# A change to a kernel

A Trainium2 kernel in Tile for eight cores. Each change is traced through the code before it is run; then its result is given, and at the end why.

## The inputs

From the reference program:

~~~python
D_MODEL = 1024
BATCH = 1
SEQ = 512
DEPTH = 1
DEC_BATCH = 1
DEC_SEQ = 512
PAST_LEN = 128
GRID_W = 64
QBLK = 128
D_PLE = 256
EPS = 1e-6
H_A = 4
DH_A = 64
W_A = H_A * 2 * DH_A
H_B = 8
KV_B = 2
REP_B = H_B // KV_B
DH_B = 64
W_B = H_B * DH_B
ROPE_THETA = 10000.0
H_C = 8
DH_C = 64
W_C = H_C * DH_C
NA_ROWS = 8
NA_COLS = 16
T5_BUCKETS = 32
T5_MAX_DIST = 128
IN_SIZES = (
    2 * H_A * DH_A, 2 * H_A * DH_A, W_A, W_A,
    W_B, KV_B * DH_B, KV_B * DH_B, W_B,
    W_C, W_C, W_C, W_C,
    3 * D_MODEL,
)
IN_W = sum(IN_SIZES)
kernel_name = "hybrid_diff_gqa_natten_encoder"
_drawn_inputs = setup_float32
def setup_float32(seed: int = 0) -> dict:
    key = jax.random.key(0)
    ks = jax.random.split(key, 20)
    f32 = jnp.float32
    def nrm(k, shape, scale):
        return jax.random.normal(k, shape, f32) * scale
    return {
        "x_prompt": nrm(ks[0], (BATCH, SEQ, D_MODEL), 1.0),
        "x_sample": nrm(ks[1], (DEC_BATCH, DEC_SEQ, D_MODEL), 1.0),
        "p_prompt": nrm(ks[2], (DEPTH, BATCH, SEQ, D_PLE), 1.0),
        "p_sample": nrm(ks[3], (DEPTH, DEC_BATCH, DEC_SEQ, D_PLE), 1.0),
        "t5_table": nrm(ks[4], (T5_BUCKETS, 2 * H_A), 0.2),
        "pre_norm_g": 1.0 + nrm(ks[5], (DEPTH, D_MODEL), 0.1),
        "w_in": nrm(ks[6], (DEPTH, D_MODEL, IN_W), D_MODEL ** -0.5),
        "lambda_qk": nrm(ks[7], (DEPTH, 4, DH_A), 0.1),
        "subln_g": 1.0 + nrm(ks[8], (DEPTH, 2 * DH_A), 0.1),
        "q_norm_g": 1.0 + nrm(ks[9], (DEPTH, DH_B), 0.1),
        "k_norm_g": 1.0 + nrm(ks[10], (DEPTH, DH_B), 0.1),
        "na_rpb": nrm(ks[11], (DEPTH, H_C, 2 * NA_ROWS - 1, 2 * NA_COLS - 1), 0.2),
        "w_branch_a": nrm(ks[12], (DEPTH, W_A, D_MODEL), W_A ** -0.5),
        "w_branch_b": nrm(ks[13], (DEPTH, W_B, D_MODEL), W_B ** -0.5),
        "w_branch_c": nrm(ks[14], (DEPTH, W_C, D_MODEL), W_C ** -0.5),
        "w_out": nrm(ks[15], (DEPTH, D_MODEL, D_MODEL), D_MODEL ** -0.5),
        "post_norm_g": 1.0 + nrm(ks[16], (DEPTH, D_MODEL), 0.1),
        "w_ple_proj": nrm(ks[17], (DEPTH, D_PLE, D_MODEL), D_PLE ** -0.5),
        "w_ple_gate": nrm(ks[18], (DEPTH, D_MODEL, D_MODEL), D_MODEL ** -0.5),
    }
def setup_float32(seed=0):
    import zlib
    import numpy as np
    out = dict(_drawn_inputs(seed))
    spreads = {}
    factors = {'q_norm_g': 8.0, 'k_norm_g': 8.0, 'na_rpb': 3.795}
    for name, (base, spread) in spreads.items():
        noise = np.random.default_rng([zlib.crc32(name.encode()), seed]).standard_normal(out[name].shape)
        drawn = base * np.exp(spread * noise) if base else spread * noise
        out[name] = __import__('jax').numpy.asarray(drawn.astype(out[name].dtype))
    for name, factor in factors.items():
        out[name] = (out[name] * factor).astype(out[name].dtype)
    return out
def setup_inputs():
    return {k: jnp.asarray(v).astype(jnp.bfloat16) for k, v in setup_float32(0).items()}
~~~

## The kernel

This version passes the check below.

~~~python
import math
import numpy as np
import concourse.bass as bass
from concourse import mybir
from concourse.kernels.custom_comms.operand import DstId, remote_transfer
from concourse.libnrt import PhysicalAddress, get_dma_mask_from_physical, logical_to_physical_core_id
BF = mybir.dt.bfloat16
F32 = mybir.dt.float32
ACTF = mybir.ActivationFunctionType
ALU = mybir.AluOpType
AX = mybir.AxisListType
GROUPS = [list(range(8))]
ENGINES = {
    mybir.EngineType.SP, mybir.EngineType.Pool, mybir.EngineType.PE, mybir.EngineType.DVE, mybir.EngineType.Activation,
}
EPS = 1e-6
NEG = -1e30
def input_shard_spec():
    return {}
def _t5_onehot():
    rel = np.arange(-511, 512)
    nb, max_exact = 16, 8
    ret = np.where(rel > 0, nb, 0)
    n = np.abs(rel)
    nf = np.maximum(n, 1).astype(np.float32)
    large = max_exact + (
        np.log(nf / np.float32(max_exact)) / np.float32(math.log(128 / max_exact)) * np.float32(nb - max_exact)
    ).astype(np.int32)
    large = np.minimum(large, nb - 1)
    bucket = ret + np.where(n < max_exact, n, large)
    oh = np.zeros((32, 1024), np.float32)
    oh[bucket, np.arange(1023)] = 1.0
    return oh
def _rope():
    t = np.arange(512)
    row, col = (t // 64).astype(np.float32), (t % 64).astype(np.float32)
    inv = np.float32(10000.0) ** (-np.arange(16, dtype=np.float32) / np.float32(16))
    ang = np.stack([row[:, None] * inv, col[:, None] * inv], axis=1)
    ang = np.stack([ang, ang], axis=2)
    cos, sin = np.cos(ang), np.sin(ang).copy()
    sin[:, :, 0, :] *= -1.0
    return cos.reshape(512, 64), sin.reshape(512, 64)
LINES = 8
def _route_to_rank0(arm):
    rank = arm.logical % 8
    node = arm.node_id_4 & 1
    first = arm.logical - rank
    target = logical_to_physical_core_id(first, node, trn_type="TRN2")
    legal = get_dma_mask_from_physical(arm.pa.phys, target)
    use = [e for e in range(16) if legal >> e & 1][-LINES:]
    assert len(use) == LINES and target // 8 == arm.pa.phys // 8
    return rank, PhysicalAddress.from_phys(target), sum(1 << e for e in use)
def _np_bf16(a):
    return np.asarray(a).astype(mybir.dt.np(BF))
def kernel(tc, ins, outs):
    nc = tc.nc
    xp, xs = ins["x_prompt"], ins["x_sample"]
    w_in = ins["w_in"]
    pid = nc.partition_id()
    s = pid % 2
    j = pid // 2
    kvg = pid // 4
    ident_d = nc.inline_tensor(_np_bf16(np.eye(128)), name="c_ident")
    oh_d = nc.inline_tensor(_np_bf16(_t5_onehot()), name="c_onehot")
    cos, sin = _rope()
    rope_np = np.stack([cos, sin], axis=1).reshape(4, 128, 2, 64).transpose(1, 2, 0, 3)
    rope_d = nc.inline_tensor(np.ascontiguousarray(rope_np.astype(np.float32)), name="c_rope")
    qc = np.arange(64)
    sc = np.clip(qc - 8, 0, 48)
    ok = (qc[None, :] >= sc[:, None]) & (qc[None, :] < sc[:, None] + 16)
    cm = np.where(ok, 0.0, NEG)[::-1]
    cmask_d = nc.inline_tensor(_np_bf16(np.concatenate([cm, cm], 0)), name="c_cmask")
    scr_a = nc.dram_tensor("scr_a", [2, 1024], BF)
    scr_c = nc.dram_tensor("scr_c", [2, 576], BF)
    zpad_d = nc.inline_tensor(_np_bf16(np.zeros((2, 48))), name="c_zpad")
    zpad2_d = nc.inline_tensor(_np_bf16(np.zeros((2, 63))), name="c_zpad2")
    with (
        tc.sbuf_pool(name="cst", bufs=1) as cp,
        tc.sbuf_pool(name="wrk", bufs=2) as wk,
        tc.psum_pool(name="ps", bufs=2) as ps,
    ):
        warm = cp.tile([128, 1], F32, name="warm")
        nc.vector.memset(warm[:], 0.0)
        nc.scalar.activation(warm[:], warm[:], ACTF.Exp)
        ident = cp.tile([128, 128], BF, name="ident")
        nc.scalar.dma_start(out=ident[:], in_=ident_d[:, :])
        xt = cp.tile([128, 4, 1024], BF, name="xt", tag="s0")
        x_parts = [slice(0, 1), slice(1, 2), slice(2, 4)]
        x_loads = [
            [
                nc.sync.dma_start(
                    out=xt[:, r, :],
                    in_=src[0, r.start * 128:r.stop * 128, :].rearrange("(a p) d -> p a d", p=128), cond=cond,
                ).ins
                for r in x_parts
            ]
            for src, cond in ((xp, s == 0), (xs, s != 0))
        ]
        for first, second in zip(*x_loads):
            tc.declare_no_dep(second, first, reason="only one of the two runs")
        def reads_x(ins, rb):
            for loads in x_loads:
                tc.add_manual_dep(
                    ins, loads[min(rb, 2)].name,
                    mybir.DependencyInfo(mybir.DependencyClass.Sync, mybir.DependencyReason.DATA),
                )
        t5t = cp.tile([32, 2], BF, name="t5t")
        oh = cp.tile([32, 1024], BF, name="oh", tag="thg")
        preg = cp.tile([128, 8], BF, name="preg")
        gq = cp.tile([128, 4, 64], BF, name="gq")
        rope = cp.tile([128, 2, 4, 64], F32, name="rope", tag="mT")
        cmask = cp.tile([128, 64], BF, name="cmask")
        lam_in = cp.tile([128, 4, 64], BF, name="lam_in")
        sgc = cp.tile([128, 1], BF, name="sgc")
        fb = cp.tile([128, 2, 16, 64], BF, name="fb")
        v = cp.tile([128, 4, 5, 66], BF, name="v")
        identf = cp.tile([128, 128], F32, name="identf")
        nhalf = cp.tile([128, 16], F32, name="nhalf")
        preg32 = cp.tile([128, 8], F32, name="preg32")
        tz = cp.tile([128, 2, 896], BF, name="tz")
        relb = cp.tile([2, 1024], BF, name="relb", tag="mtile")
        tcols = [j * 128, 512 + j * 128, 3328 + j * 128, 3840 + j * 128, 1536 + j * 128, 2816 + j * 128, 4864 + j * 128]
        wTall = cp.tile([128, 8, 8, 128], BF, name="wTall", tag="s1")
        wT = [wTall[:, i] for i in range(7)]
        wV = cp.tile([128, 8, 512], BF, name="wV", tag="s2")
        xo = cp.tile([128, 1024], BF, name="xo")
        po = cp.tile([128, 256], BF, name="po")
        def wslice(col, n):
            return w_in[0, :, bass.ds(col, n)].rearrange("(k p) n -> p k n", p=128)
        def ldT(i):
            nc.sync.dma_start(out=wT[i], in_=wslice(tcols[i], 128))
        def rsqrt(out, in_, n):
            nc.gpsimd.tensor_tensor(out=out, in0=in_, in1=nhalf[:, 0:n], op=ALU.pow)
        ssq = cp.tile([128, 8], F32, name="ssq")
        rx = cp.tile([128, 8], F32, name="rx")
        hT = cp.tile([128, 8, 512], BF, name="hT", tag="s3")
        def row_factor(src, i, eng):
            junk = wk.tile([128, 1024], BF, name="junk")
            if eng:
                r = nc.scalar.activation(junk[:], src, ACTF.Square, accum_out=ssq[:, i:i + 1])
            else:
                r = nc.vector.tensor_tensor_reduce(
                    out=junk[:], in0=src, in1=src, scale=1.0, scalar=0.0, op0=ALU.mult, op1=ALU.add,
                    accum_out=ssq[:, i:i + 1],
                )
            if i < 4:
                reads_x(r.ins, i)
        def rsqrt_rows(a, b):
            nc.vector.tensor_scalar(
                out=ssq[:, a:b], in0=ssq[:, a:b], scalar1=1.0 / 1024, scalar2=EPS, op0=ALU.mult, op1=ALU.add
            )
            rsqrt(rx[:, a:b], ssq[:, a:b], b - a)
        flip = [0]
        def evac(out, in_):
            flip[0] ^= 1
            if flip[0]:
                nc.scalar.copy(out=out, in_=in_)
            else:
                nc.vector.tensor_copy(out=out, in_=in_)
        def x_block(rb, act):
            src, dst, rows = xt[:, rb, :], hT, slice(rb * 128, (rb + 1) * 128)
            for kg in range(2):
                tp = ps.tile([128, 4, 128], BF, name="tp0", tag=["tp", "S", "o", "pj"][rb], bufs=2)
                for k in range(4):
                    t = nc.tensor.transpose(tp[:, k, :], src[:, (kg * 4 + k) * 128:(kg * 4 + k + 1) * 128], ident[:])
                    reads_x(t.ins, rb)
                if kg and act:
                    for k in range(4):
                        nc.scalar.activation(
                            dst[:, 4 + k, rows], tp[:, k, :], ACTF.Copy, scale=preg32[:, 4 + k:5 + k]
                        )
                else:
                    nc.vector.tensor_tensor(
                        out=dst[:, kg * 4:kg * 4 + 4, rows], in0=tp[:],
                        in1=preg[:, kg * 4:kg * 4 + 4].unsqueeze(2).to_broadcast([128, 4, 128]), op=ALU.mult,
                    )
        RB = cp.tile([128, 512], F32, name="RB", tag="x1T")
        bqk = cp.tile([128, 4, 192], F32, name="bqk", tag="x1")
        bk, bq = bqk[:, :, 0:64], bqk[:, :, 64:192]
        def token_proj(rb, part):
            p = ps.tile([128, 512], F32, name="pj", bufs=2)
            c = part * 256
            for k in range(8):
                nc.tensor.matmul(
                    p[:, 0:256], lhsT=hT[:, k, rb * 128:(rb + 1) * 128], rhs=wV[:, k, c:c + 256],
                    start=(k == 0), stop=(k == 7),
                )
            if part == 0:
                nc.scalar.activation(bqk[:, rb, :], p[:, 64:256], ACTF.Copy, scale=rx[:, rb:rb + 1])
                nc.vector.tensor_scalar(
                    out=v[:, rb, 2, 0:64], in0=p[:, 0:64], scalar1=rx[:, rb:rb + 1], scalar2=None, op0=ALU.mult
                )
            else:
                pv4 = p[:, 0:256].rearrange("p (g d) -> p g d", d=64)
                nc.scalar.activation(v[:, rb, 0:2, 0:64], pv4[:, 0:2], ACTF.Copy, scale=rx[:, rb:rb + 1])
                nc.vector.tensor_scalar(
                    out=v[:, rb, 3:5, 0:64], in0=pv4[:, 2:4], scalar1=rx[:, rb:rb + 1], scalar2=None, op0=ALU.mult
                )
        def projT(i):
            p = ps.tile([128, 512], F32, name="pj", bufs=2)
            for k in range(8):
                nc.tensor.matmul(p[:], lhsT=wT[i][:, k, :], rhs=hT[:, k, :], start=(k == 0), stop=(k == 7))
            return p
        def proj_halves(i, then):
            p = ps.tile([128, 512], F32, name="pj", bufs=2)
            for k in range(8):
                nc.tensor.matmul(p[:], lhsT=wT[i][:, k, :], rhs=hT[:, k, :], start=(k == 0), stop=(k == 7))
                if k == 3:
                    yield
            then(p)
            yield
        def evac_qk(p, scale, name, rev=0):
            t = cp.tile([128, 512], BF, name=name)
            o, a, r = t[:], p[:], RB[:]
            if rev:
                o, a, r = (z.rearrange("p (a b) -> p a b", b=rev) for z in (o, a, r))
                o = o[:, :, ::-1]
            nc.vector.scalar_tensor_tensor(out=o, in0=a, scalar=scale, in1=r, op0=ALU.mult, op1=ALU.mult)
            return t
        ysend = [cp.tile([128, 512], BF, name=f"ysend{b}") for b in range(3)]
        yrecv = [cp.tile([128, 8, 64], BF, name=f"yrecv{b}") for b in range(3)]
        gT = [None] * 3
        def gate(b, p):
            gx = wk.tile([128, 512], BF, name="gx")
            nc.vector.tensor_tensor(out=gx[:], in0=p[:], in1=RB[:], op=ALU.mult)
            th = wk.tile([128, 512], BF, name="th")
            nc.scalar.activation(th[:], gx[:], ACTF.Tanh, scale=0.5)
            g = cp.tile([128, 512], BF, name=f"gT{b}")
            nc.vector.scalar_tensor_tensor(out=g[:], in0=th[:], scalar=1.0, in1=gx[:], op0=ALU.add, op1=ALU.mult)
            if b == 0:
                nc.vector.tensor_scalar(out=g[:], in0=g[:], scalar1=sg4[:], scalar2=None, op0=ALU.mult)
            gT[b] = g
        with tc.manual_schedule(engines=ENGINES):
            nc.vector.memset(nhalf[:], -0.5)
            with nc.allow_non_contiguous_dma(reason="small"):
                nc.gpsimd.dma_start(out=preg[:], in_=ins["pre_norm_g"][0, :].rearrange("(k p) -> p k", p=128))
                nc.gpsimd.dma_start(out=t5t[:], in_=ins["t5_table"][:, bass.ds(j * 2, 2)])
            nc.scalar.dma_start(out=oh[:], in_=oh_d[:, :])
            nc.gpsimd.dma_start(
                out=scr_c[:, 48:513],
                in_=ins["na_rpb"][0, bass.ds(j * 2, 2), :, :].rearrange("h a b -> h (a b)"),
            )
            nc.scalar.dma_start(out=scr_c[:, 0:48], in_=zpad_d[:, :])
            nc.gpsimd.dma_start(out=scr_c[:, 513:576], in_=zpad2_d[:, :])
            nc.scalar.dma_start(out=gq[:, 0, :], in_=ins["q_norm_g"][0, :].partition_broadcast(128))
            nc.gpsimd.dma_start(out=gq[:, 2, :], in_=ins["k_norm_g"][0, :].partition_broadcast(128))
            nc.gpsimd.dma_start(out=cmask[:], in_=cmask_d[:, :])
            nc.gpsimd.dma_start(out=lam_in[:], in_=ins["lambda_qk"][0, :, :].partition_broadcast(128))
            with nc.allow_non_contiguous_dma(reason="small"):
                nc.gpsimd.dma_start(out=sgc[:], in_=ins["subln_g"][0, :].unsqueeze(1))
            nc.gpsimd.tensor_copy(out=identf[:], in_=ident[:])
            for a in range(2):
                nc.gpsimd.memset(fb[:, :, 15 * a:15 * a + 1, :], 0.0)
            nc.gpsimd.memset(v[:, :, 0:2, 64:66], 1.0)
            nc.gpsimd.memset(v[:, :, 2:5, 64:66], 2.0)
            nc.sync.dma_start(out=wV[:, :, 64:128], in_=wslice(2560 + kvg * 64, 64))
            nc.sync.dma_start(out=wV[:, :, 128:256], in_=wslice(2048 + j * 128, 128))
            nc.sync.dma_start(out=wV[:, :, 0:64], in_=wslice(2688 + kvg * 64, 64))
            nc.sync.dma_start(out=rope[:], in_=rope_d[:, :, :, :])
            for a in range(2):
                for h in range(2):
                    nc.sync.dma_start(
                        out=fb[a * 64:(a + 1) * 64, h, a:a + 15, :],
                        in_=bass.AP(scr_c, h * 576, [[1, 64], [31, 15], [1, 64]]),
                    )
            ldT(0)
            ldT(1)
            nc.vector.tensor_copy(out=preg32[:], in_=preg[:])
            gsw = gq[:].rearrange("p (i c) (a h f) -> p i c a h f", c=2, a=2, h=2)
            for i in range(2):
                for hh in range(2):
                    nc.gpsimd.tensor_copy(out=gsw[:, i, 1, :, hh, :], in_=gsw[:, i, 0, :, 1 - hh, :])
            for rb in range(4):
                x_block(rb, rb < 3)
            row_factor(xt[:, 0, :], 0, False)
            row_factor(xt[:, 1, :], 1, True)
            rsqrt_rows(0, 2)
            row_factor(xt[:, 2, :], 2, True)
            row_factor(xt[:, 3, :], 3, False)
            rsqrt_rows(2, 4)
            tabq = cp.tile([128, 2, 4, 2, 64], F32, name="tabq", tag="wpe")
            tabk = cp.tile([128, 2, 4, 64], F32, name="tabk")
            for c in range(2):
                nc.gpsimd.tensor_tensor(
                    out=tabk[:, c], in0=rope[:, c], in1=gq[:, 2 + c, :].unsqueeze(1).to_broadcast([128, 4, 64]),
                    op=ALU.mult,
                )
                for h in range(2):
                    nc.vector.scalar_tensor_tensor(
                        out=tabq[:, c, :, h, :], in0=rope[:, c], scalar=0.125,
                        in1=gq[:, c, :].unsqueeze(1).to_broadcast([128, 4, 64]), op0=ALU.mult, op1=ALU.mult,
                    )
            sqk = cp.tile([128, 4, 3], F32, name="sqk")
            rqk = cp.tile([128, 4, 3], F32, name="rqk")
            sq = cp.tile([128, 4, 192], F32, name="sq", tag="pe")
            k32 = cp.tile([128, 4, 64], F32, name="k32", tag="rpk")
            k2 = cp.tile([128, 4, 64], F32, name="k2", tag="rp2")
            q32 = cp.tile([128, 4, 128], F32, name="q32", tag="wg5")
            q2 = cp.tile([128, 4, 128], F32, name="q2", tag="wg4")
            def rope_swap(eng, out, x, tab, rb):
                xv = x[:, rb].rearrange("p (g h f) -> p g h f", h=2, f=16)
                sv = tab[:, rb].rearrange("p (g h f) -> p g h f", h=2, f=16)
                tv = out[:, rb].rearrange("p (g h f) -> p g h f", h=2, f=16)
                for hh in range(2):
                    eng.tensor_tensor(out=tv[:, :, hh, :], in0=xv[:, :, 1 - hh, :], in1=sv[:, :, hh, :], op=ALU.mult)
            tq = [tabq[:, c].rearrange("p a h d -> p a (h d)") for c in range(2)]
            for rb in range(4):
                token_proj(rb, 0)
                nc.scalar.activation(sq[:, rb, :], bqk[:, rb, :], ACTF.Square)
                rope_swap(nc.gpsimd, k2, bk, tabk[:, 1], rb)
                nc.vector.reduce_sum(
                    out=sqk[:, rb, :], in_=sq[:, rb, :].rearrange("p (h d) -> p h d", d=64), axis=AX.X
                )
                rope_swap(nc.vector if rb % 2 else nc.gpsimd, q2, bq, tq[1], rb)
                if rb % 2:
                    sl = slice(rb - 1, rb + 1)
                    nc.vector.tensor_scalar(
                        out=sqk[:, sl], in0=sqk[:, sl], scalar1=1.0 / 64, scalar2=EPS, op0=ALU.mult, op1=ALU.add
                    )
                    rsqrt(
                        rqk[:, sl].rearrange("p a b -> p (a b)"), sqk[:, sl].rearrange("p a b -> p (a b)"), 6
                    )
                if rb == 1:
                    nc.vector.tensor_tensor(out=q32[:, 0:2], in0=bq[:, 0:2], in1=tq[0][:, 0:2], op=ALU.mult)
            nc.vector.tensor_tensor(out=k32[:], in0=bk, in1=tabk[:, 0], op=ALU.mult)
            nc.vector.tensor_tensor(out=k32[:], in0=k32[:], in1=k2[:], op=ALU.add)
            nc.vector.tensor_tensor(out=q32[:, 2:4], in0=bq[:, 2:4], in1=tq[0][:, 2:4], op=ALU.mult)
            nc.vector.tensor_tensor(out=q32[:], in0=q32[:], in1=q2[:], op=ALU.add)
            rps = ps.tile([128, 512], F32, name="pj", bufs=2)
            for rb in range(4):
                nc.tensor.matmul(
                    rps[:, rb * 128:(rb + 1) * 128], lhsT=rx[:, rb:rb + 1].to_broadcast([128, 128]), rhs=identf[:],
                    start=True, stop=True,
                )
            nc.scalar.copy(out=RB[:], in_=rps[:])
            relp = [ps.tile([2, 512], F32, name="S", bufs=2) for _ in range(2)]
            for c in range(2):
                nc.tensor.matmul(relp[c][:], lhsT=t5t[:], rhs=oh[:, c * 512:(c + 1) * 512], start=True, stop=True)
                nc.scalar.copy(out=relb[:, c * 512:(c + 1) * 512], in_=relp[c][:])
            nc.sync.dma_start(out=wV[:, :, 256:384], in_=wslice(1024 + j * 128, 128))
            nc.sync.dma_start(out=wV[:, :, 384:512], in_=wslice(4352 + j * 128, 128))
            ldT(5)
            ldT(4)
            nc.sync.dma_start(out=scr_a[:, :], in_=relb[:])
            pq = projT(0)
            pk = projT(1)
            kn = cp.tile([128, 4, 2, 64], BF, name="kn")
            nc.vector.tensor_tensor(out=k32[:], in0=k32[:], in1=rqk[:, :, 0:1].to_broadcast([128, 4, 64]), op=ALU.mult)
            nc.scalar.copy(out=kn[:, :, 0, :], in_=k32[:])
            qn = [cp.tile([128, 4, 2, 64], BF, name=f"qn{h}", tag=f"yo{h}") for h in range(2)]
            for h in range(2):
                for dd in range(2):
                    nc.vector.tensor_tensor(
                        out=qn[h][:, :, dd, :], in0=q32[:, :, h * 64:(h + 1) * 64],
                        in1=rqk[:, :, 1 + h:2 + h].to_broadcast([128, 4, 64]), op=ALU.mult,
                    )
                if h == 0:
                    nc.vector.tensor_tensor(out=kn[:, :, 1, :], in0=k32[:], in1=kn[:, :, 0, :], op=ALU.subtract)
            aqT = evac_qk(pq, 0.125, "aqT", 128)
            akT = evac_qk(pk, 1.0, "akT")
            def tok2T(src, name):
                tp = ps.tile([128, 4, 128], BF, name="tp", bufs=2)
                for rb in range(4):
                    nc.tensor.transpose(tp[:, rb, :], src[:, rb].rearrange("p h d -> p (h d)"), ident[:])
                t = cp.tile([128, 512], BF, name=name)
                nc.scalar.copy(out=t[:], in_=tp[:].rearrange("p a d -> p (a d)"))
                return t
            bkT = tok2T(kn, "bkT")
            bqT = [tok2T(qn[h], f"bqT{h}") for h in range(2)]
        tc.no_sync_barrier()
        wg = [cp.tile([128, 8, 512], BF, name=f"wg{c}", tag="s0" if c == 0 else f"wg{c}") for c in range(6)]
        wb = cp.tile([128, 12, 1024], BF, name="wb")
        with tc.manual_schedule(engines={mybir.EngineType.SP, mybir.EngineType.Pool}):
            for i in (2, 3, 6):
                ldT(i)
            for h, (xx, pp) in enumerate([(xp, ins["p_prompt"]), (xs, ins["p_sample"])]):
                nc.sync.dma_start(out=xo[h * 64:(h + 1) * 64, :], in_=xx[0, bass.ds(pid * 64, 64), :])
                nc.sync.dma_start(out=po[h * 64:(h + 1) * 64, :], in_=pp[0, 0, bass.ds(pid * 64, 64), :])
            nc.sync.dma_start(out=tz[:], in_=bass.AP(scr_a, 0, [[1, 128], [1024, 2], [1, 896]]))
            big = []
            def load(out, in_):
                big.append(nc.sync.dma_start(out=out, in_=in_).ins)
                if len(big) > 2:
                    tc.add_manual_dep(
                        big[-1], big[-3].name,
                        mybir.DependencyInfo(mybir.DependencyClass.Sync, mybir.DependencyReason.DATA),
                    )
            for c in (1, 2, 3, 4, 5, 0):
                load(wg[c][:], w_in[0, :, 5376 + c * 512:5376 + (c + 1) * 512].rearrange("(k p) n -> p k n", p=128))
            for b in (1, 0, 2):
                load(
                    wb[:, 4 * b:4 * b + 4, :],
                    ins[f"w_branch_{'abc'[b]}"][0, :, :].rearrange("(k p) n -> p k n", p=128),
                )
            lprod = cp.tile([128, 2, 64], F32, name="lprod")
            lamv = lam_in[:].rearrange("p (a b) d -> p a b d", a=2)
            nc.gpsimd.tensor_tensor(out=lprod[:], in0=lamv[:, :, 0, :], in1=lamv[:, :, 1, :], op=ALU.mult)
            lsum = cp.tile([128, 2], F32, name="lsum")
            nc.vector.reduce_sum(out=lsum[:], in_=lprod[:], axis=AX.X)
            lexp = cp.tile([128, 2], F32, name="lexp")
            nc.scalar.activation(lexp[:], lsum[:], ACTF.Exp)
            nlam = cp.tile([128, 1], F32, name="nlam")
            nc.vector.scalar_tensor_tensor(
                out=nlam[:], in0=lexp[:, 1:2], scalar=-0.2, in1=lexp[:, 0:1], op0=ALU.add, op1=ALU.subtract
            )
            sg4 = cp.tile([128, 1], F32, name="sg4")
            nc.vector.tensor_scalar(out=sg4[:], in0=sgc[:], scalar1=0.4, scalar2=None, op0=ALU.mult)
            for h in range(2):
                nc.gpsimd.tensor_tensor(
                    out=fb[:, h], in0=fb[:, h], in1=cmask[:].unsqueeze(1).to_broadcast([128, 16, 64]), op=ALU.add
                )
            def softmax(S, bias_ap, total=None):
                nmx = wk.tile([128, 1], F32, name="nmx", bufs=6)
                P = wk.tile([128, 512], BF, name="P", bufs=4)
                if bias_ap is not None:
                    t = wk.tile([128, 512], F32, name="t", tag="t", bufs=3)
                    nc.vector.tensor_tensor_reduce(
                        out=t[:], in0=S[:], in1=bias_ap, scale=-1.0, scalar=3.0e38, op0=ALU.add, op1=ALU.min,
                        accum_out=nmx[:],
                    )
                    nc.scalar.activation(P[:], t[:], ACTF.Exp, bias=nmx[:], scale=-1.0, accum_out=total)
                else:
                    nc.vector.tensor_reduce(out=nmx[:], in_=S[:], axis=AX.X, op=ALU.max, negate=True)
                    nc.scalar.activation(P[:], S[:], ACTF.Exp, bias=nmx[:], scale=1.0)
                return P
            def transposed(P):
                tp = ps.tile([128, 4, 128], BF, name="tp", bufs=2)
                for kb in range(4):
                    nc.tensor.transpose(tp[:, kb, :], P[:, kb * 128:(kb + 1) * 128], ident[:])
                PT = wk.tile([128, 4, 128], BF, name="PT", bufs=3)
                nc.vector.tensor_copy(out=PT[:], in_=tp[:])
                return PT
            def pv(PT, v, n):
                o = ps.tile([128, 512], F32, name="o", bufs=2)
                for kb in range(4):
                    nc.tensor.matmul(o[:, 0:n], lhsT=PT[:, kb, :], rhs=v(kb), start=(kb == 0), stop=(kb == 3))
                return o
            def finish(b, qb, yn):
                rev = [128, 128, 64][b]
                def rows(ap):
                    ap = ap.rearrange("p (a r) -> p a r", r=rev)
                    return ap if b == 1 else ap[:, :, ::-1]
                tp = ps.tile([128, 4, 128], BF, name="tp", bufs=2)
                nc.tensor.transpose(tp[:, 0, :], yn[:], ident[:])
                nc.vector.tensor_tensor(
                    out=rows(ysend[b][:, qb * 128:(qb + 1) * 128]), in0=tp[:, 0, :].rearrange("p (a r) -> p a r", r=rev),
                    in1=rows(gT[b][:, qb * 128:(qb + 1) * 128]), op=ALU.mult,
                )
            def exchange(cc, b):
                inc = cc.remote_dma_broadcast_einops(
                    yrecv[b][:], ysend[b][:], remote_sem=cc.sems[b], rearrange="R p (S r) -> S p R r", sizes={"r": 64}
                )
                cc.wait_inc(cc.sems[b], inc, acquire=[yrecv[b][:]])
            class TileA:
                def __init__(self, qb, m):
                    self.qb, self.m = qb, m
                def scores(self):
                    m, qb = self.m, self.qb
                    S = ps.tile([128, 512], F32, name="S", bufs=2)
                    i = nc.tensor.matmul(
                        S[:], lhsT=aqT[m * 64:(m + 1) * 64, qb * 128:(qb + 1) * 128], rhs=akT[m * 64:(m + 1) * 64, :],
                        start=True, stop=True,
                    )
                    off = 384 - 128 * qb
                    self.l = wk.tile([128, 1], F32, name="rl", bufs=6)
                    self.P = softmax(S, tz[:, m, off:off + 512], self.l[:])
                    heads_a[qb, m] = self
                    return i
                def turn(self):
                    if self.m == 0:
                        return
                    first = heads_a[self.qb, 0]
                    c = wk.tile([128, 1], F32, name="c")
                    nc.vector.reciprocal(out=c[:], in_=self.l[:])
                    nc.vector.scalar_tensor_tensor(
                        out=c[:], in0=c[:], scalar=first.l[:], in1=nlam[:], op0=ALU.mult, op1=ALU.mult
                    )
                    both = wk.tile([128, 512], BF, name="both")
                    nc.vector.scalar_tensor_tensor(
                        out=both[:], in0=self.P[:], scalar=c[:], in1=first.P[:], op0=ALU.mult, op1=ALU.add
                    )
                    self.PT = transposed(both)
                def values(self):
                    if self.m == 0:
                        return
                    o = pv(self.PT, lambda kb: v[:, kb, 0:2, 0:64], 128)
                    rl = wk.tile([128, 1], F32, name="rl", bufs=6)
                    nc.vector.reciprocal(out=rl[:], in_=heads_a[self.qb, 0].l[:])
                    y = wk.tile([128, 128], F32, name="y")
                    nc.scalar.activation(y[:], o[:, 0:128], ACTF.Copy, scale=rl[:])
                    ss = wk.tile([128, 1], F32, name="ss")
                    junk = wk.tile([128, 128], F32, name="junk2")
                    nc.vector.tensor_tensor_reduce(
                        out=junk[:], in0=y[:], in1=y[:], scale=1.0, scalar=0.0, op0=ALU.mult, op1=ALU.add,
                        accum_out=ss[:],
                    )
                    nc.vector.tensor_scalar(
                        out=ss[:], in0=ss[:], scalar1=1.0 / 128, scalar2=EPS, op0=ALU.mult, op1=ALU.add
                    )
                    r = wk.tile([128, 1], F32, name="r")
                    rsqrt(r[:], ss[:], 1)
                    yn = wk.tile([128, 128], BF, name="yn")
                    nc.vector.tensor_scalar(out=yn[:], in0=y[:], scalar1=r[:], scalar2=None, op0=ALU.mult)
                    return lambda: finish(0, self.qb, yn)
            class TileBC:
                def __init__(self, b, qb, h, qk, vv, bias):
                    self.a = (b, qb, h, qk, vv, bias)
                def scores(self):
                    b, qb, h, qk, vv, bias = self.a
                    S = ps.tile([128, 512], F32, name="S", bufs=2)
                    ql, kr = qk(h)
                    i = nc.tensor.matmul(S[:], lhsT=ql[:, qb * 128:(qb + 1) * 128], rhs=kr, start=True, stop=True)
                    self.P = softmax(S, bias(h, qb))
                    return i
                def turn(self):
                    self.PT = transposed(self.P)
                def values(self):
                    b, qb, h, qk, vv, bias = self.a
                    o = pv(self.PT, lambda kb: vv(h, kb), 65)
                    if h == 0:
                        heads_bc[b, qb] = wk.tile([128, 128], BF, name="yn")
                    yn = heads_bc[b, qb]
                    rl = wk.tile([128, 1], F32, name="rl", bufs=6)
                    nc.vector.reciprocal(out=rl[:], in_=o[:, 64:65])
                    nc.scalar.activation(yn[:, h * 64:(h + 1) * 64], o[:, 0:64], ACTF.Copy, scale=rl[:])
                    if h == 1:
                        return lambda: finish(b, qb, yn)
            heads_a, heads_bc, late = {}, {}, {}
            tiles = [
                TileBC(1, qb, h, lambda h: (bqT[h][:], bkT[:]), lambda h, kb: v[:, kb, 2, 0:65], lambda h, qb: None)
                for qb in range(4) for h in range(2)
            ]
            tiles += [TileA(qb, m) for qb in range(4) for m in range(2)]
            tiles += [
                TileBC(
                    2, qb, h, lambda h: (late["cqT"][h * 64:(h + 1) * 64, :], late["ckT"][h * 64:(h + 1) * 64, :]),
                    lambda h, kb: v[:, kb, 3 + h, 0:65],
                    lambda h, qb: fb[:, h, 7 - 2 * qb:15 - 2 * qb, :].rearrange("p a k -> p (a k)"),
                )
                for qb in range(4) for h in range(2)
            ]
            thg = cp.tile([128, 6, 512], BF, name="thg")
            hTo = cp.tile([128, 8, 128], BF, name="hTo")
            pT = cp.tile([128, 2, 128], BF, name="pT")
            rxh = cp.tile([128, 1], F32, name="rxh")
            xoT = cp.tile([128, 8, 128], BF, name="xoT")
            def own_rows():
                row_factor(xo[:], 4, True)
                rsqrt_rows(4, 5)
                nc.vector.tensor_scalar(out=rxh[:], in0=rx[:, 4:5], scalar1=0.5, scalar2=None, op0=ALU.mult)
                for kg in range(2):
                    tp = ps.tile([128, 4, 128], BF, name="tp", bufs=2)
                    for k in range(4):
                        nc.tensor.transpose(tp[:, k, :], xo[:, (kg * 4 + k) * 128:(kg * 4 + k + 1) * 128], ident[:])
                    nc.vector.tensor_tensor(
                        out=hTo[:, kg * 4:kg * 4 + 4, :], in0=tp[:],
                        in1=preg[:, kg * 4:kg * 4 + 4].unsqueeze(2).to_broadcast([128, 4, 128]), op=ALU.mult,
                    )
                    nc.scalar.copy(out=xoT[:, kg * 4:kg * 4 + 4, :], in_=tp[:])
                tp = ps.tile([128, 4, 128], BF, name="tp", bufs=2)
                for k in range(2):
                    nc.tensor.transpose(tp[:, k, :], po[:, k * 128:(k + 1) * 128], ident[:])
                nc.vector.tensor_copy(out=pT[:], in_=tp[:, 0:2, :])
            def own_gate(c):
                p = ps.tile([128, 512], F32, name="pj", bufs=2)
                for k in range(8):
                    nc.tensor.matmul(p[:], lhsT=hTo[:, k, :], rhs=wg[c][:, k, :], start=(k == 0), stop=(k == 7))
                    if k == 3:
                        yield
                nc.scalar.activation(thg[:, c, :], p[:], ACTF.Tanh, scale=rxh[:])
                yield
            def last_loads():
                late["wpe"] = wpe = cp.tile([128, 2, 1024], BF, name="wpe")
                load(wpe[:], ins["w_ple_proj"][0, :, :].rearrange("(k p) n -> p k n", p=128))
                late["wo"] = wo = cp.tile([128, 8, 1024], BF, name="wo", tag="s1")
                for i in range(2):
                    load(
                        wo[:, 4 * i:4 * i + 4, :],
                        ins["w_out"][0, i * 512:(i + 1) * 512, :].rearrange("(k p) n -> p k n", p=128),
                    )
                late["pgb"] = pgb = cp.tile([128, 1024], BF, name="pgb", tag="rp2")
                load(pgb[:], ins["post_norm_g"][0, :].partition_broadcast(128))
                late["wpg"] = [cp.tile([128, 4, 1024], BF, name=f"wpg{i}", tag=f"s{2 + i}") for i in range(2)]
                for i in range(2):
                    load(
                        late["wpg"][i][:],
                        ins["w_ple_gate"][0, i * 512:(i + 1) * 512, :].rearrange("(k p) n -> p k n", p=128),
                    )
            def ple(c):
                if c == 0:
                    late["pe"] = cp.tile([128, 1024], BF, name="pe")
                p = ps.tile([128, 512], F32, name="pj", bufs=2)
                for k in range(2):
                    nc.tensor.matmul(
                        p[:], lhsT=pT[:, k, :], rhs=late["wpe"][:, k, c * 512:(c + 1) * 512], start=(k == 0), stop=(k == 1)
                    )
                if c == 0:
                    late["xope"] = cp.tile([128, 1024], F32, name="xope", tag="wg4")
                sl = slice(c * 512, (c + 1) * 512)
                nc.scalar.activation(late["pe"][:, sl], p[:], ACTF.Copy, scale=0.5)
                nc.vector.scalar_tensor_tensor(
                    out=late["xope"][:, sl], in0=p[:], scalar=0.5, in1=xo[:, sl], op0=ALU.mult, op1=ALU.add
                )
            def own_x(c):
                if c == 0:
                    late["ax"] = cp.tile([128, 1024], F32, name="ax", tag="wg3")
                p = ps.tile([128, 512], F32, name="pj", bufs=2)
                for k in range(8):
                    nc.tensor.matmul(
                        p[:], lhsT=xoT[:, k, :], rhs=late["wpg"][k // 4][:, k % 4, c * 512:(c + 1) * 512],
                        start=(k == 0), stop=(k == 7),
                    )
                    if k == 3:
                        yield
                nc.scalar.copy(out=late["ax"][:, c * 512:(c + 1) * 512], in_=p[:])
                yield
            prs = {}
            def branch(b, c):
                p = ps.tile([128, 512], F32, name="pj", bufs=2)
                for k in range(4):
                    nc.tensor.matmul(
                        p[:], lhsT=yrecv[b][:, 2 * k:2 * k + 2, :].rearrange("p a r -> p (a r)"),
                        rhs=wb[:, 4 * b + k, c * 512:(c + 1) * 512], start=(k == 0), stop=(k == 3),
                    )
                prs[b, c] = pr = wk.tile([128, 512], BF, name="pr", bufs=6)
                nc.vector.scalar_tensor_tensor(
                    out=pr[:], in0=thg[:, 2 * b + c, :], scalar=1.0, in1=p[:], op0=ALU.add, op1=ALU.mult
                )
            def branch_sum(c):
                prs["s", c] = a2 = wk.tile([128, 512], BF, name="a2")
                nc.vector.tensor_tensor(out=a2[:], in0=prs[0, c][:], in1=prs[1, c][:], op=ALU.add)
            def once(*fs):
                for f in fs:
                    f()
                yield
            def put(name, f):
                return lambda p: late.__setitem__(name, f(p))
            gates = [proj_halves(4 + b, lambda p, b=b: gate(b, p)) for b in range(3)]
            av = [once(lambda rb=rb: token_proj(rb, 1)) for rb in range(4)]
            fill = [[av[0]]]
            cq = proj_halves(2, put("cqT", lambda p: evac_qk(p, 0.125, "cqT", 64)))
            ck = proj_halves(3, put("ckT", lambda p: evac_qk(p, 1.0, "ckT")))
            own = [own_gate(c) for c in range(6)]
            fill += [[cq, av[1]], [cq], [ck, av[2]], [ck], [once(own_rows), gates[0]], [gates[0], av[3]], [gates[2]]]
            fill += [[gates[2], once(last_loads)]]
            for c in (1, 2, 3, 4, 5, 0):
                fill += [[own[c]], [own[c]]]
            ax = [own_x(c) for c in range(2)]
            fill += [[once(lambda: ple(0), lambda: ple(1), lambda: branch(1, 0))], [once(lambda: branch(1, 1)), ax[0]]]
            fill += [[ax[0], once(lambda: branch(0, 0), lambda: branch_sum(0))]]
            with tc.collective(replica_groups=GROUPS, shared_outs=[y[:] for y in yrecv], sems=3) as cc:
                ahead = [tiles[0].scores(), tiles[1].scores()]
                for _ in gates[1]:
                    pass
                tiles[0].turn()
                done = {}
                def complete(i):
                    if done.get(i):
                        done[i]()
                    for last, b in ((15, 1), (15, 0), (23, 2)):
                        if i == last:
                            exchange(cc, b)
                for i, t in enumerate(tiles):
                    if i + 2 < len(tiles):
                        ahead.append(tiles[i + 2].scores())
                    if i + 1 < len(tiles):
                        tiles[i + 1].turn()
                    complete(i - 1)
                    done[i] = t.values()
                    for g in fill[i]:
                        with tc.issue_after(ahead[min(i + 2, 23)].ins):
                            next(g)
                complete(23)
            branch(0, 1)
            branch_sum(1)
            for _ in ax[1]:
                pass
            wo, wpg, pgb, pe, xope, axs = (late[n] for n in ("wo", "wpg", "pgb", "pe", "xope", "ax"))
            every = [cp.tile([128, 2, 8, 256], BF, name=f"every{c}", tag=f"wg{c + 1}") for c in range(2)]
            with tc.collective(replica_groups=GROUPS, shared_outs=[e[:] for e in every], sems=4, stream="out") as cc:
                mtile = cp.tile([128, 1024], BF, name="mtile")
                mT = cp.tile([128, 8, 128], BF, name="mT")
                zg = cp.tile([128, 1024], BF, name="zg", tag="x1")
                zT = cp.tile([128, 8, 128], BF, name="zT", tag="x1T")
                def transpose_half(src, dst, c, act):
                    tp = ps.tile([128, 4, 128], BF, name="tp", bufs=2)
                    for k in range(4):
                        nc.tensor.transpose(tp[:, k, :], src[:, (c * 4 + k) * 128:(c * 4 + k + 1) * 128], ident[:])
                    (nc.scalar.copy if act else nc.vector.tensor_copy)(out=dst[:, c * 4:c * 4 + 4, :], in_=tp[:])
                halves = [slice(0, 512), slice(512, 1024)]
                for c in range(2):
                    branch(2, c)
                    nc.vector.tensor_tensor(out=mtile[:, halves[c]], in0=prs["s", c][:], in1=prs[2, c][:], op=ALU.add)
                for c in range(2):
                    transpose_half(mtile, mT, c, True)
                zp = [ps.tile([128, 512], F32, name="S", bufs=2) for _ in range(2)]
                for kg in range(2):
                    for c in range(2):
                        for k in range(4 * kg, 4 * kg + 4):
                            nc.tensor.matmul(
                                zp[c][:], lhsT=mT[:, k, :], rhs=wo[:, k, halves[c]], start=(k == 0), stop=(k == 7)
                            )
                zs = cp.tile([128, 2], F32, name="zs")
                for c in range(2):
                    nc.vector.tensor_tensor(out=zg[:, halves[c]], in0=zp[c][:], in1=pgb[:, halves[c]], op=ALU.mult)
                    transpose_half(zg, zT, c, c == 0)
                    junk = wk.tile([128, 512], BF, name="junk3", tag="junk")
                    nc.scalar.activation(junk[:], zp[c][:], ACTF.Square, accum_out=zs[:, c:c + 1])
                zt = cp.tile([128, 1], F32, name="zt")
                nc.vector.tensor_tensor(out=zt[:], in0=zs[:, 0:1], in1=zs[:, 1:2], op=ALU.add)
                nc.vector.tensor_scalar(
                    out=zt[:], in0=zt[:], scalar1=1.0 / 1024, scalar2=4 * EPS, op0=ALU.mult, op1=ALU.add
                )
                zr = cp.tile([128, 1], F32, name="zr")
                rsqrt(zr[:], zt[:], 1)
                bp = [ps.tile([128, 512], F32, name="bp", tag="pj" if i < 2 else "o", bufs=2) for i in range(4)]
                for i, ks in ((0, (0, 4)), (1, (0, 4)), (0, (4, 8)), (1, (4, 8)), (2, (0, 8)), (3, (0, 8))):
                    for k in range(*ks):
                        nc.tensor.matmul(
                            bp[i][:, 0:256], lhsT=zT[:, k, :], rhs=wpg[k // 4][:, k % 4, i * 256:(i + 1) * 256],
                            start=(k == 0), stop=(k == 7),
                        )
                x1pe = cp.tile([128, 1024], BF, name="x1pe", tag="wg5")
                yos, ths = [], []
                def out_gate(i):
                    sl = slice(i * 256, (i + 1) * 256)
                    l = wk.tile([128, 256], F32, name="gl", tag="gx")
                    nc.vector.scalar_tensor_tensor(
                        out=l[:], in0=bp[i][:, 0:256], scalar=zr[:], in1=axs[:, sl], op0=ALU.mult, op1=ALU.add
                    )
                    ths.append(wk.tile([128, 256], BF, name="gth", tag="th"))
                    nc.scalar.activation(ths[i][:], l[:], ACTF.Tanh, scale=0.5)
                def out_row(i):
                    sl = slice(i * 256, (i + 1) * 256)
                    nc.vector.scalar_tensor_tensor(
                        out=x1pe[:, sl], in0=zg[:, sl], scalar=zr[:], in1=xope[:, sl], op0=ALU.mult, op1=ALU.add
                    )
                def out_sum(i):
                    sl = slice(i * 256, (i + 1) * 256)
                    u = wk.tile([128, 256], BF, name="gu", tag="a2")
                    nc.vector.tensor_tensor(out=u[:], in0=ths[i][:], in1=pe[:, sl], op=ALU.mult)
                    yo = cp.tile([128, 256], BF, name=f"yo_{i}", tag=f"yo{i}")
                    nc.vector.tensor_tensor(out=yo[:], in0=u[:], in1=x1pe[:, sl], op=ALU.add)
                    yos.append(yo)
                out_row(0)
                for i in range(4):
                    out_gate(i)
                    if i < 3:
                        out_row(i + 1)
                    if i:
                        out_sum(i - 1)
                out_sum(3)
                for arm in tc.SwitchCoreId([mybir.EngineType.Pool], n=256):
                    rank, at, mask = _route_to_rank0(arm)
                    for i in range(4):
                        cc.remote_dma_fused([
                            remote_transfer(
                                dst_ids=[DstId(rid=at.rid, pnc=at.pnc)], dma_engine_mask=mask,
                                remote_sem=cc.sems[i].sem, src=yos[i][:], dst=every[i // 2][:, i % 2, rank, :],
                            )
                        ])
                    if rank == 0:
                        for i in range(4):
                            cc.wait_inc(cc.sems[i], 8 * LINES, acquire=[every[i // 2][:, i % 2]])
                for i in range(4):
                    c, q = divmod(i, 2)
                    sl = slice(i * 256, (i + 1) * 256)
                    for si in range(2):
                        nc.sync.dma_start(
                            out=outs[si][0, :, sl].rearrange("(r p) d -> p r d", p=64),
                            in_=every[c][si * 64:(si + 1) * 64, q, :, :], cond=(pid == 0),
                        )
~~~

## The check

Each version is built for the chip and then run in the instruction-level simulator with its race detector on. The run must end, and the outputs must be finite and agree with the reference within bounds. A version can fail by a data race, a semaphore race, a deadlock, NaN or inf, wrong values, a read of memory that it has not written, or a refusal by the build. The simulator fills memory that was never written with NaN and refuses most reads of bytes that still belong to an earlier tile. Tile gives a tile its slot at its first write; tiles of one tag take their slots in the order in which the code first writes them, while other ready work may be reordered; a deadlock over slots is found when the kernel is built. The race detector takes semaphore waits and drains, with what follows from them, as order. Queue order serves between TensorE's matmuls and transposes, except in the row-tile case below; on another engine it does not order a compute instruction's write after an earlier compute instruction's read, whatever the distance. It also counts as data races, when nothing orders them, two engines on one PSUM bank and 32-partition quadrant, reads included; two matmuls from different row tiles of one tiling mode into one bank and quadrant; and two Pool instructions in which different Q7 cores both read or both write the same 16 partitions, the cores being counted from each operand's start partition. A wait on an engine's compute instruction covers its earlier compute instructions. Most reads of SBUF or PSUM bytes last written under another tensor's name are refused, padding included.

## Change 1, to the kernel above

~~~diff
--- before.py
+++ after.py
@@ -385,7 +385,7 @@
                         big[-1], big[-3].name,
                         mybir.DependencyInfo(mybir.DependencyClass.Sync, mybir.DependencyReason.DATA),
                     )
-            for c in (1, 2, 3, 4, 5, 0):
+            for c in (2, 3, 0, 1, 4, 5):
                 load(wg[c][:], w_in[0, :, 5376 + c * 512:5376 + (c + 1) * 512].rearrange("(k p) n -> p k n", p=128))
             for b in (1, 0, 2):
                 load(
@@ -572,6 +572,12 @@
             def last_loads():
                 late["wpe"] = wpe = cp.tile([128, 2, 1024], BF, name="wpe")
                 load(wpe[:], ins["w_ple_proj"][0, :, :].rearrange("(k p) n -> p k n", p=128))
+                late["wpg"] = [cp.tile([128, 4, 1024], BF, name=f"wpg{i}", tag=f"s{2 + i}") for i in range(2)]
+                for i in range(2):
+                    load(
+                        late["wpg"][i][:],
+                        ins["w_ple_gate"][0, i * 512:(i + 1) * 512, :].rearrange("(k p) n -> p k n", p=128),
+                    )
                 late["wo"] = wo = cp.tile([128, 8, 1024], BF, name="wo", tag="s1")
                 for i in range(2):
                     load(
@@ -580,12 +586,6 @@
                     )
                 late["pgb"] = pgb = cp.tile([128, 1024], BF, name="pgb", tag="rp2")
                 load(pgb[:], ins["post_norm_g"][0, :].partition_broadcast(128))
-                late["wpg"] = [cp.tile([128, 4, 1024], BF, name=f"wpg{i}", tag=f"s{2 + i}") for i in range(2)]
-                for i in range(2):
-                    load(
-                        late["wpg"][i][:],
-                        ins["w_ple_gate"][0, i * 512:(i + 1) * 512, :].rearrange("(k p) n -> p k n", p=128),
-                    )
             def ple(c):
                 if c == 0:
                     late["pe"] = cp.tile([128, 1024], BF, name="pe")
@@ -595,7 +595,7 @@
                         p[:], lhsT=pT[:, k, :], rhs=late["wpe"][:, k, c * 512:(c + 1) * 512], start=(k == 0), stop=(k == 1)
                     )
                 if c == 0:
-                    late["xope"] = cp.tile([128, 1024], F32, name="xope", tag="wg4")
+                    late["xope"] = cp.tile([128, 1024], F32, name="xope", tag="wg3")
                 sl = slice(c * 512, (c + 1) * 512)
                 nc.scalar.activation(late["pe"][:, sl], p[:], ACTF.Copy, scale=0.5)
                 nc.vector.scalar_tensor_tensor(
@@ -603,7 +603,7 @@
                 )
             def own_x(c):
                 if c == 0:
-                    late["ax"] = cp.tile([128, 1024], F32, name="ax", tag="wg3")
+                    late["ax"] = cp.tile([128, 1024], F32, name="ax", tag="s0")
                 p = ps.tile([128, 512], F32, name="pj", bufs=2)
                 for k in range(8):
                     nc.tensor.matmul(
@@ -636,18 +636,19 @@
             def put(name, f):
                 return lambda p: late.__setitem__(name, f(p))
             gates = [proj_halves(4 + b, lambda p, b=b: gate(b, p)) for b in range(3)]
-            av = [once(lambda rb=rb: token_proj(rb, 1)) for rb in range(4)]
-            fill = [[av[0]]]
             cq = proj_halves(2, put("cqT", lambda p: evac_qk(p, 0.125, "cqT", 64)))
             ck = proj_halves(3, put("ckT", lambda p: evac_qk(p, 1.0, "ckT")))
             own = [own_gate(c) for c in range(6)]
-            fill += [[cq, av[1]], [cq], [ck, av[2]], [ck], [once(own_rows), gates[0]], [gates[0], av[3]], [gates[2]]]
-            fill += [[gates[2], once(last_loads)]]
-            for c in (1, 2, 3, 4, 5, 0):
-                fill += [[own[c]], [own[c]]]
+            av = [once(lambda rb=rb: token_proj(rb, 1)) for rb in range(4)]
             ax = [own_x(c) for c in range(2)]
-            fill += [[once(lambda: ple(0), lambda: ple(1), lambda: branch(1, 0))], [once(lambda: branch(1, 1)), ax[0]]]
-            fill += [[ax[0], once(lambda: branch(0, 0), lambda: branch_sum(0))]]
+            br = {(b, c): once(lambda b=b, c=c: branch(b, c)) for b in range(2) for c in range(2)}
+            fill = [
+                [av[0]], [cq, av[1]], [cq], [ck, av[2]], [ck], [once(own_rows), gates[0]], [gates[0], av[3]], [gates[2]],
+                [gates[2], once(last_loads)],
+                [own[2]], [own[2]], [own[3]], [own[3]], [own[0]], [own[0]], [own[1]],
+                [own[1], br[1, 0]], [br[1, 1]], [own[4], once(lambda: ple(0), lambda: ple(1))], [own[4], br[0, 0]],
+                [own[5], once(lambda: branch_sum(0))], [own[5], br[0, 1]], [once(lambda: branch_sum(1)), ax[0]], [ax[0]],
+            ]
             with tc.collective(replica_groups=GROUPS, shared_outs=[y[:] for y in yrecv], sems=3) as cc:
                 ahead = [tiles[0].scores(), tiles[1].scores()]
                 for _ in gates[1]:
@@ -657,7 +658,7 @@
                 def complete(i):
                     if done.get(i):
                         done[i]()
-                    for last, b in ((15, 1), (15, 0), (23, 2)):
+                    for last, b in ((13, 1), (15, 0), (23, 2)):
                         if i == last:
                             exchange(cc, b)
                 for i, t in enumerate(tiles):
@@ -671,8 +672,6 @@
                         with tc.issue_after(ahead[min(i + 2, 23)].ins):
                             next(g)
                 complete(23)
-            branch(0, 1)
-            branch_sum(1)
             for _ in ax[1]:
                 pass
             wo, wpg, pgb, pe, xope, axs = (late[n] for n in ("wo", "wpg", "pgb", "pe", "xope", "ax"))
~~~

### Trace

1. Hunks in order.
 - Load order of `wg` becomes (2,3,0,1,4,5): tags wg2, wg3, s0, wg1, wg4, wg5; SP queue and the `big` chain.
 - `last_loads`: the two `wpg` loads (tags s2, s3) now precede `wo` (s1) and `pgb` (rp2).
 - `xope` moves from tag wg4 to wg3.
 - `ax` moves from tag wg3 to s0.
 - `fill` is rebuilt: own gates run 2,3,0,1,4,5; the four branches A and B, both `branch_sum` calls and `ple` get new turns; PSUM tag pj, wk tags pr and a2.
 - The exchange of branch 1 moves from `complete(15)` to `complete(13)`: `ysend[1]`, `yrecv[1]`, `cc.sems[1]`.
 - `branch(0, 1)` and `branch_sum(1)` leave the tail after the loop.

2. Length and turns of `fill`. Indices 0-7 are the first printed line, 8 is `[gates[2], once(last_loads)]`, 9-10 own 2, 11-12 own 3, 13-14 own 0, 15 own 1, 16 own 1 with branch(1,0), 17 branch(1,1), 18 own 4 with ple, 19 own 4 with branch(0,0), 20 own 5 with sum 0, 21 own 5 with branch(0,1), 22 sum 1 with ax[0], 23 ax[0]. That is 24 entries for 24 tiles, so `fill[i]` stays in range. Each generator with two yields (`own_gate`, `proj_halves`, `own_x`) gets two `next` calls, and each `once` gets one. No StopIteration arises. `ax[1]` is drained after the loop, as it was.

3. Is every gate column ready before its branch? `branch(b,c)` reads `thg[:, 2 * b + c, :]`. Branch(1,0) needs column 2 (written at 10), branch(1,1) column 3 (12), branch(0,0) column 0 (14), branch(0,1) column 1 (16, used at 21). Branch(2,c), after the loop, needs columns 4 (19) and 5 (21). Each write is traced before its read. `branch_sum(0)` at 20 reads `prs[0,0]` (19) and `prs[1,0]` (16). `branch_sum(1)` at 22 reads `prs[0,1]` (21) and `prs[1,1]` (17). The lambdas bind `b=b, c=c`. No missing dictionary key and no unwritten read.

4. Does a branch read `yrecv` before its exchange is traced? `complete(i - 1)` runs in iteration i before the fill. Exchange 1 is traced in iteration 14, its first reader in 16. Exchange 0 is traced in iteration 16, its first reader in 19. Exchange 2 comes with `complete(23)` after the loop, its reader later. The acquire of `yrecv[b][:]` in `wait_inc` therefore precedes each reader. Exchange 1 sends `ysend[1]`, whose last column block is written by `finish(1, 3, yn)`, run as `done[7]` in iteration 8. The whole tile is written.

5. Could the earlier wait hang? Pool keeps program order here. If `wait_inc` sits on Pool, then exchange 1 in iteration 14 stands between `rsqrt` of tile 13 and `rsqrt` of tile 15. Tile 15 on this core then waits for all eight sends of branch B. Each send stands in front of its own core's wait, and of what it needs, B tiles 0-7 and Pool work up to tile 13 need no receipt of an exchange. Exchange 0 needs tile 15's `finish(0, 3, ...)`, which needs that `rsqrt`, which needs exchange 1: a chain, with no edge back. On PE, branch(1,0) may wait for exchange 1, and every remote send it needs rests on earlier PE work of that remote core. The order 1, 0, 2 and the separate semaphore for each `b` are kept, so no increment can satisfy another wait.

6. pj banks, two buffers. At 18 own 4 is half accumulated in one bank while `ple(0)` and `ple(1)` each take a pj tile. Can the second find a slot? The free pool gives `ple(1)` the bank of `ple(0)` once ACT has written `pe` and DVE has written `xope`. Both readers depend only on `wpe`, `pT`, `xo` and the release of wg3, and own 3 ended at 12. Even if a slot rotation made `ple(1)` wait for own 4, own 4's second half needs `hTo`, `wg[4]` and its issue edge to `ahead[21]`, and nothing from `ple(1)`; PE is not among the manually scheduled engines of this region, so nothing printed forces `ple(1)` in front of it. The other turns place at most one pj tile inside an open half: 1 and 3 as before; at 16, 19 and 21 the gate finishes first. The open groups lie in separate banks, so the Trainium skill's warning on two groups in one bank does not apply: one group's starting matmul clears bits only in its own 2 KiB bank.

7. Slot chains.
 - s0: `xt`, `wg[0]`, `ax`. The load of `wg[0]` is now third; it waits for the readers of `xt`, all in the first region. `ax` is first written at 23, by ACT after own_x, and the last read of `wg[0]` is at 14.
 - wg3: `wg[3]`, then `xope` at 18, last read at 12.
 - wg4: `q2`, `wg[4]`, with no third user now; own 4 reads at 18-19, after `xope` has left that tag, so the old placement's conflict is gone.
 - wg5: `q32`, `wg[5]` (last read 21), `x1pe` in the tail.
 - wg1 and wg2: `every0` and `every1` after own 1 (16) and own 2 (10).
 Sizes per partition: `ax` and `xope` are 4096 bytes against 8192 for the slots, so no tag grows. Tail readers use `late["ax"]` and `late["xope"]`, the same names that were written.

8. SP order in `last_loads`: wpe, wpg0, wpg1, wo halves, pgb. wpg0 takes s2 from `wV`, whose last reader is `token_proj(3, 1)` at 6. wpg1 takes s3 from `hT`, whose last reader is `gates[2]`, finished at 8 just before `last_loads` in the same list; `gates[1]` finished before the loop. wo takes s1 from `wTall`, also last read by `gates[2]`. Does any of these readers need an SP load queued behind wpg? `gates[2]` needs `wT[6]`, loaded at the head of the region; the `token_proj` and gate data are all loaded earlier. No cycle. The `big[-3]` dependency always points backwards on one queue and waits for completion, so it only paces.

9. `wg` loads: wg2, wg3, s0, wg1, wg4, wg5 wait for tiles of the first region only (`xt`, `q2`, `q32`) or for nothing. The `q2` and `q32` readers are DVE work that needs no load after the barrier. The consumption order 2,3,0,1,4,5 matches the load order.

10. wk rings: pr has six buffers for exactly six tiles, (1,0), (1,1), (0,0), (0,1), (2,0), (2,1). a2 has two buffers: sums 0 and 1 live until `mtile` is formed, and the `gu` tiles come later. Neither ring stalls on a later reader.

11. Removed lines: `branch(0, 1)` and `branch_sum(1)` reappear at 21 and 22, inside the first collective. Their inputs come from exchange 0, traced at 16, and no wait is lost with the removal. No operand changes engine or memory kind.

12. Weighing: no certain fault was found. The riskiest new access is `ax` in slot s0 with `xope` in wg3; turns 14 and 12 (`own[0]` and `own[3]` ended) close them. Next in risk is the Pool wait of exchange 1 ahead of tile 15, closed by each send preceding its wait. Remaining doubt lies in the slot scheduling of pj around `ple`. The forecast is that the version passes.

Verdict before the run: it passes the check (chance of passing: 88 in 100).

### Result

The version passed the check.

## Why change 1 passed

A near version read memory that it had not written, or went out of bounds:

~~~text
concourse.bass_interp.WorkerFailure: Worker process crashed during simulation: 3 (exit code 1)
Worker 3 raised RuntimeError: Attempt to read data for sbuf tensor thg_457 (id: 72) accessed memory that's potentially conflicting with
- oh_123 (line 108, id: 10)
~~~

From that version to this one:

~~~diff
--- before.py
+++ after.py
@@ -386,5 +386,5 @@
                         mybir.DependencyInfo(mybir.DependencyClass.Sync, mybir.DependencyReason.DATA),
                     )
-            for c in (1, 2, 3, 4, 5, 0):
+            for c in (2, 3, 0, 1, 4, 5):
                 load(wg[c][:], w_in[0, :, 5376 + c * 512:5376 + (c + 1) * 512].rearrange("(k p) n -> p k n", p=128))
             for b in (1, 0, 2):
@@ -596,5 +596,5 @@
                     )
                 if c == 0:
-                    late["xope"] = cp.tile([128, 1024], F32, name="xope", tag="wg4")
+                    late["xope"] = cp.tile([128, 1024], F32, name="xope", tag="wg3")
                 sl = slice(c * 512, (c + 1) * 512)
                 nc.scalar.activation(late["pe"][:, sl], p[:], ACTF.Copy, scale=0.5)
@@ -604,5 +604,5 @@
             def own_x(c):
                 if c == 0:
-                    late["ax"] = cp.tile([128, 1024], F32, name="ax", tag="wg3")
+                    late["ax"] = cp.tile([128, 1024], F32, name="ax", tag="s0")
                 p = ps.tile([128, 512], F32, name="pj", bufs=2)
                 for k in range(8):
@@ -646,7 +646,7 @@
                 [av[0]], [cq, av[1]], [cq], [ck, av[2]], [ck], [once(own_rows), gates[0]], [gates[0], av[3]], [gates[2]],
                 [gates[2], once(last_loads)],
-                [own[1]], [own[1]], [own[2]], [own[2]], [own[3]], [own[3]], [own[4]],
-                [own[4], br[1, 0]], [br[1, 1]], [own[5], once(lambda: ple(0), lambda: ple(1))], [own[5], br[0, 0]],
-                [own[0], once(lambda: branch_sum(0))], [own[0], br[0, 1]], [once(lambda: branch_sum(1)), ax[0]], [ax[0]],
+                [own[2]], [own[2]], [own[3]], [own[3]], [own[0]], [own[0]], [own[1]],
+                [own[1], br[1, 0]], [br[1, 1]], [own[4], once(lambda: ple(0), lambda: ple(1))], [own[4], br[0, 0]],
+                [own[5], once(lambda: branch_sum(0))], [own[5], br[0, 1]], [once(lambda: branch_sum(1)), ax[0]], [ax[0]],
             ]
             with tc.collective(replica_groups=GROUPS, shared_outs=[y[:] for y in yrecv], sems=3) as cc:
~~~

Six gate columns share one tile, so the order of the own gates against the branches is the easiest thing to break. `branch(b, c)` reads `thg[:, 2 * b + c, :]`, and only the second step of `own_gate(c)` writes column c.

In the near version `[own[5], br[0, 0]]` is entry 19, while both `own[0]` steps stand at entries 20 and 21. `branch(0, 0)` therefore reads column 0 before any write to it. The tile has the tag of `oh` (`tag="thg"`): `oh` fills 2048 bytes on partitions 0-31, which are the places of columns 0 and 1. Column 1 was written by `own[1]` at entry 10, so column 0 still holds `oh`'s bytes. The message names `thg` and `oh`. It does not name the reading instruction, but only `branch(0, 0)` reads column 0, and every other column is written before its branch there.

In this version `[own[0]], [own[0]]` are entries 13 and 14, before entry 19. Every other column is also written in time: column 2 at 10, 3 at 12, 1 at 16 and, for the branches after the loop, 4 at 19 and 5 at 21. The rule, from the stated check, is that most reads must find their own tile's written bytes.

On a chip. No chip run of this version is shown, and a pass in the simulator leaves that open.

The trace in hindsight. Step 3 decided it: column 0 is written at 14 and read at 19.

Step 5 rests on a guess, "If `wait_inc` sits on Pool", and step 12 then states as fact "the Pool wait of exchange 1 ahead of tile 15". By default `cc.wait_inc` only declares a coming count and holds no engine; later accesses of `yrecv[1]` wait, but tile 15's `rsqrt` does not wait for the count of exchange 1.

Step 6 says "Both readers depend only on `wpe`, `pT`, `xo` and the release of wg3". The ACT copy also needs slot `pe`, earlier held by `sq`, whose readers are in the first region.

Step 11 says "Their inputs come from exchange 0". That leaves out `prs[1, 1]`, which `branch_sum(1)` also reads and which comes from exchange 1; it is formed at 17, so the order still holds.

The pass settles, for the simulator, the doubt over pj slots around `ple`.

To carry over. When work that fills slices of one shared tile is reordered, list for each slice the turn that writes it and the turn of its first read, and check what an earlier tile of the same tag left in the slices still unwritten.
